# A change to a kernel

A Trainium2 kernel in Tile. Each change is traced through the code before it is run; then its result is given, and at the end why.

## The reference

~~~python
import jax, jax.numpy as jnp
from jax import lax
import numpy as np
D_MODEL = 1024
BATCH = 1
SEQ = 1024
DEPTH = 1
N_META = 16
GLA_HEADS = 4
GLA_DK = D_MODEL // 2
GLA_DV = D_MODEL
GLA_DKH = GLA_DK // GLA_HEADS
GLA_DVH = GLA_DV // GLA_HEADS
GLA_RANK = 16
GATE_TAU = 16.0
CHUNK = 64
META_PAD = CHUNK - N_META
CONF_CH = D_MODEL
CONF_K = 31
D_FF = 2816
FFN_K = 3
IN_WIDTHS = (GLA_DK, GLA_DK, GLA_DV, GLA_DV, GLA_RANK, 2 * CONF_CH, D_MODEL, D_MODEL)
N_IN = sum(IN_WIDTHS)
RMS_EPS = 1e-6
LN_EPS = 1e-5
kernel_name = "gla_conformer_gated_hybrid_block"
def split_points(widths):
    pts, acc = [], 0
    for w in widths[:-1]:
        acc += w
        pts.append(acc)
    return pts
def rms_norm(x, g):
    xf = x.astype(jnp.float32)
    y = xf * lax.rsqrt(jnp.mean(xf * xf, axis=-1, keepdims=True) + RMS_EPS)
    return (y * g.astype(jnp.float32)).astype(x.dtype)
def layer_norm(x, g, b):
    xf = x.astype(jnp.float32)
    mu = jnp.mean(xf, axis=-1, keepdims=True)
    var = jnp.mean(jnp.square(xf - mu), axis=-1, keepdims=True)
    y = (xf - mu) * lax.rsqrt(var + LN_EPS)
    return (y * g.astype(jnp.float32) + b.astype(jnp.float32)).astype(x.dtype)
def causal_dwconv(x, w, b):
    K, C = w.shape
    out = lax.conv_general_dilated(
        x, w[:, None, :].astype(x.dtype), window_strides=(1,), padding=[(K - 1, 0)],
        dimension_numbers=("NWC", "WIO", "NWC"), feature_group_count=C)
    return out + b.astype(x.dtype)
def gla_chunked(q, k, v, log_a):
    out_dtype = v.dtype
    q, k, v, log_a = (t.astype(jnp.float32) for t in (q, k, v, log_a))
    B, H, T, dk = q.shape
    dv = v.shape[-1]
    n = T // CHUNK
    def to_chunks(t):
        return jnp.moveaxis(t.reshape(B, H, n, CHUNK, t.shape[-1]), 2, 0)
    qc, kc, vc, ac = (to_chunks(t) for t in (q, k, v, log_a))
    mask = jnp.tril(jnp.ones((CHUNK, CHUNK), dtype=bool))[:, :, None]
    def step(S, inp):
        qi, ki, vi, ai = inp
        b = jnp.cumsum(ai, axis=-2)
        b_last = b[..., -1:, :]
        o_inter = jnp.einsum('bhck,bhkv->bhcv', qi * jnp.exp(b), S)
        diff = b[..., :, None, :] - b[..., None, :, :]
        decay = jnp.where(mask, jnp.exp(jnp.where(mask, diff, 0.0)), 0.0)
        scores = jnp.einsum('bhik,bhjk,bhijk->bhij', qi, ki, decay)
        o = o_inter + jnp.einsum('bhij,bhjv->bhiv', scores, vi)
        S_new = S * jnp.exp(b_last)[..., 0, :, None] + jnp.einsum(
            'bhck,bhcv->bhkv', ki * jnp.exp(b_last - b), vi)
        return S_new, o
    S0 = jnp.zeros((B, H, dk, dv), jnp.float32)
    _, oc = lax.scan(step, S0, (qc, kc, vc, ac))
    return jnp.moveaxis(oc, 0, 2).reshape(B, H, T, dv).astype(out_dtype)
def setup_inputs(seed: int = 0) -> dict:
    key = jax.random.key(seed)
    ks = jax.random.split(key, 24)
    nrm = lambda k, shape, s: jax.random.normal(k, shape, jnp.float32) * s
    return {
        "x": nrm(ks[0], (BATCH, SEQ, D_MODEL), 1.0),
        "meta_tokens": nrm(ks[1], (N_META, D_MODEL), 1.0),
        "norm_mix_g": 1.0 + nrm(ks[2], (DEPTH, D_MODEL), 0.02),
        "w_in": nrm(ks[3], (DEPTH, D_MODEL, N_IN), D_MODEL ** -0.5),
        "w_alpha_up": nrm(ks[4], (DEPTH, GLA_RANK, GLA_DK), GLA_RANK ** -0.5),
        "b_alpha": nrm(ks[5], (DEPTH, GLA_DK), 0.1),
        "gla_norm_g": 1.0 + nrm(ks[6], (DEPTH, GLA_DV), 0.02),
        "w_gla_o": nrm(ks[7], (DEPTH, GLA_DV, D_MODEL), GLA_DV ** -0.5),
        "conf_dw_w": nrm(ks[8], (DEPTH, CONF_K, CONF_CH), CONF_K ** -0.5),
        "conf_dw_b": nrm(ks[9], (DEPTH, CONF_CH), 0.02),
        "conf_ln_g": 1.0 + nrm(ks[10], (DEPTH, CONF_CH), 0.02),
        "conf_ln_b": nrm(ks[11], (DEPTH, CONF_CH), 0.02),
        "w_conf_o": nrm(ks[12], (DEPTH, CONF_CH, D_MODEL), CONF_CH ** -0.5),
        "w_out": nrm(ks[13], (DEPTH, D_MODEL, D_MODEL), D_MODEL ** -0.5),
        "norm_ffn_g": 1.0 + nrm(ks[14], (DEPTH, D_MODEL), 0.02),
        "w_up": nrm(ks[15], (DEPTH, D_MODEL, 2 * D_FF), D_MODEL ** -0.5),
        "ffn_dw_w": nrm(ks[16], (DEPTH, FFN_K, D_FF), FFN_K ** -0.5),
        "ffn_dw_b": nrm(ks[17], (DEPTH, D_FF), 0.02),
        "w_down": nrm(ks[18], (DEPTH, D_FF, D_MODEL), D_FF ** -0.5),
        "final_norm_g": 1.0 + nrm(ks[19], (D_MODEL,), 0.02),
    }
def reference(x, meta_tokens, norm_mix_g, w_in, w_alpha_up, b_alpha, gla_norm_g, w_gla_o,
              conf_dw_w, conf_dw_b, conf_ln_g, conf_ln_b, w_conf_o, w_out, norm_ffn_g,
              w_up, ffn_dw_w, ffn_dw_b, w_down, final_norm_g):
    B, S, D = x.shape
    L = S + N_META
    meta = jnp.broadcast_to(meta_tokens[None].astype(x.dtype), (B, N_META, D))
    h = jnp.concatenate([meta, x], axis=1)
    pts = split_points(IN_WIDTHS)
    seq_pad = [(0, 0), (0, 0), (META_PAD, 0), (0, 0)]
    def heads(t):
        return t.reshape(B, L, GLA_HEADS, -1).transpose(0, 2, 1, 3)
    for l in range(DEPTH):
        u = rms_norm(h, norm_mix_g[l])
        proj = u @ w_in[l]
        q, k, v, r, a_lr, c_in, g_gla, g_conf = jnp.split(proj, pts, axis=-1)
        log_a = jax.nn.log_sigmoid(
            (a_lr @ w_alpha_up[l] + b_alpha[l]).astype(jnp.float32)) / GATE_TAU
        qh = jnp.pad(heads(q) * (GLA_DKH ** -0.5), seq_pad)
        kh = jnp.pad(heads(k), seq_pad)
        vh = jnp.pad(heads(v), seq_pad)
        ah = jnp.pad(heads(log_a), seq_pad)
        o = gla_chunked(qh, kh, vh, ah)[:, :, META_PAD:]
        o = rms_norm(o.transpose(0, 2, 1, 3), gla_norm_g[l].reshape(GLA_HEADS, GLA_DVH))
        o = o.reshape(B, L, GLA_DV) * jax.nn.silu(r)
        br_gla = o @ w_gla_o[l]
        c1, c2 = jnp.split(c_in, 2, axis=-1)
        c = c1 * jax.nn.sigmoid(c2)
        c = causal_dwconv(c, conf_dw_w[l], conf_dw_b[l])
        c = layer_norm(c, conf_ln_g[l], conf_ln_b[l])
        br_conf = jax.nn.silu(c) @ w_conf_o[l]
        merged = jax.nn.sigmoid(g_gla) * br_gla + jax.nn.sigmoid(g_conf) * br_conf
        h = h + merged @ w_out[l]
        u = rms_norm(h, norm_ffn_g[l])
        a, bv = jnp.split(u @ w_up[l], 2, axis=-1)
        a = causal_dwconv(a, ffn_dw_w[l], ffn_dw_b[l])
        h = h + (jax.nn.silu(a) * bv) @ w_down[l]
    h = rms_norm(h, final_norm_g)
    return h[:, N_META:]
_drawn_inputs = setup_inputs
def setup_inputs(seed=0):
    import zlib
    import numpy as np
    out = dict(_drawn_inputs(seed))
    spreads = {}
    factors = {'norm_mix_g': 3.497,
     'b_alpha': 3.729,
     'gla_norm_g': 8.0,
     'conf_dw_b': 19.407,
     'conf_ln_g': 59.064,
     'conf_ln_b': 64.0,
     'norm_ffn_g': 12.124,
     'ffn_dw_b': 16.78,
     'final_norm_g': 8.046}
    for name, (base, spread) in spreads.items():
        noise = np.random.default_rng([zlib.crc32(name.encode()), seed]).standard_normal(out[name].shape)
        drawn = base * np.exp(spread * noise) if base else spread * noise
        out[name] = __import__('jax').numpy.asarray(drawn.astype(out[name].dtype))
    for name, factor in factors.items():
        out[name] = (out[name] * factor).astype(out[name].dtype)
    return out
~~~

## The kernel

This version passes the check below. Parts that the changes do not touch are left out, as marked.

~~~python
from collections import deque
from contextlib import ExitStack
import numpy as np
import concourse.bass as bass
import concourse.tile as tile
from concourse import mybir
from concourse.masks import make_identity
F32 = mybir.dt.float32
F32R = mybir.dt.float32r
U8 = mybir.dt.uint8
AF = mybir.ActivationFunctionType
ALU = mybir.AluOpType
P = 128
D = 1024
KT = D // P
SEQ = 1024
META = 16
L = SEQ + META
T0 = META - 2
LQ = L - T0
HEADS = 4
DVH = 256
CH = 128
NCH = SEQ // CH
TAU = 16.0
CONV_K = 31
DFF = 2816
FT = DFF // P
G = 2
RMS_EPS = 1e-6
LN_EPS = 1e-5
NSLOT = 34
SLOT = 1040
HA = 520
QA = HA // 2
CHUNKS_A = [(i * QA, QA) for i in range(4)]
CHUNKS_L = [(0, 348), (348, 346), (694, 346)]
HT = 516
QT = HT // 2
HEADS_UP = 4
HEADS_A = 4
CHUNKS_H = [(0, QT), (QT, QT), (HT, QT), (HT + QT, LQ - HT - QT)]
CHUNKS_Q = [(0, 342), (342, 342), (684, 342)]
BANDS = [64, 32, 16]
FINE = [8, 4, 2, 1]
PV = {}
_o = 0
for _n, _w in [("mix_g", KT), ("b_alpha", HEADS), ("gla_g", KT), ("dw_w", KT * CONV_K), ("dw_b", KT),
               ("ln_g", KT), ("ln_b", KT), ("ffn_g", KT), ("fdw_w", FT * 3), ("fdw_b", FT), ("fin_g", KT)]:
    PV[_n] = _o
    _o += _w
NPV = _o
def level_masks():
    m = np.zeros((P, len(FINE), CH), np.float32)
    j, i = np.arange(P)[:, None], np.arange(P)[None, :]
    for n, s in enumerate(FINE):
        m[:, n] = (j // (2 * s) == i // (2 * s)) & (j % (2 * s) < s) & (i % (2 * s) >= s)
    return m.reshape(P, -1)
def build(ctx, tc, xT, w_mix, w_o3, w_up, w_dn, w_au, pvec, masks, outT):
    nc = tc.nc
    V, S, PO, PE = nc.vector, nc.scalar, nc.gpsimd, nc.tensor
    cst = ctx.enter_context(tc.tile_pool(name="cst", bufs=1))
    slots = ctx.enter_context(tc.tile_pool(name="slots", bufs=NSLOT))
    wraw = ctx.enter_context(tc.tile_pool(name="wraw", bufs=3))
    wspl = ctx.enter_context(tc.tile_pool(name="wspl", bufs=4))
    sm = ctx.enter_context(tc.tile_pool(name="sm", bufs=2))
    uid = [0]
    banks = {}
    def open_banks(**pools):
        if "stack" in banks:
            banks["stack"].close()
            banks.clear()
        banks["stack"] = ExitStack()
        for name, (bufs, width) in pools.items():
            uid[0] += 1
            pool = tc.tile_pool(name=f"{name}_{uid[0]}", bufs=bufs, space=bass.MemoryType.PSUM)
            banks[name] = (banks["stack"].enter_context(pool), width)
    dr = ctx.enter_context(tc.tile_pool(name="dr", bufs=1, space=bass.MemoryType.DRAM))
    def slot(dt=F32, nm="s"):
        uid[0] += 1
        return slots.tile([P, SLOT], dt, tag="slot", name=f"{nm}_{uid[0]}")
    def bank(name):
        uid[0] += 1
        pool, width = banks[name]
        return pool.tile([P, width], F32, tag=name, name=f"{name}_{uid[0]}")
    def psum():
        return bank("prod")[:, :512] if "prod" in banks else bank("mm")
    def psumg():
        return bank("prod")[:, :512] if "prod" in banks else bank("g")
    open_banks(mm=(4, 512), g=(4, 512))
    def small(shape, tag, dt=F32, bufs=None):
        uid[0] += 1
        return sm.tile(shape, dt, tag=tag, name=f"{tag}_{uid[0]}", bufs=bufs)
    def tmp512():
        return small([P, HA], "t512", bufs=5)
    pv = cst.tile([P, NPV], F32, name="pv")
    ones = cst.tile([P, P], F32, name="ones")
    V.memset(ones, 1.0 / D)
    ident = cst.tile([P, P], F32, name="ident")
    make_identity(nc, ident)
    msk = cst.tile([P, len(FINE) * CH], U8, name="msk")
    Pt = cst.tile([P, SEQ], F32, name="Pt")
    PO.memset(Pt, 0.0)
    wau = cst.tile([P, 512], F32R, name="wau")
    nhalf = cst.tile([P, NCH + 1], F32, name="nhalf")
    V.memset(nhalf, -0.5)
    nba = cst.tile([P, HEADS], F32, name="nba")
    def pcol(name, i):
        return pv[:, PV[name] + i : PV[name] + i + 1]
    epsr = cst.tile([P, 1], F32, name="epsr")
    V.memset(epsr, RMS_EPS)
    epsl = cst.tile([P, 1], F32, name="epsl")
    V.memset(epsl, LN_EPS)
    def exp_ln_tables():
        tc.keep_in_program_order(S.preload_act_table_set("natural_log_exp_and_others"))
    def load_alpha(src):
        with tc.high_priority(offset=10000):
            raw = wraw.tile([P, 1024], F32, tag="raw", name="wr_a")
            hl = wspl.tile([P, 1024], F32R, tag="hi", name="wh_a")
            nc.sync.dma_start(raw, src)
            S.activation(hl, raw, AF.Copy)
            lo, full = (t.rearrange("p (k n) -> p k n", n=P)[:, :, 96:112] for t in (hl, raw))
            V.tensor_tensor(lo, full, lo.bitcast(F32), op=ALU.subtract)
        return hl, None
    def pin(ins):
        if rate["pinned"]:
            tc.keep_in_program_order(ins)
    def load_raw(src):
        uid[0] += 1
        raw = wraw.tile([P, 1024], F32, tag="raw", name=f"wr_{uid[0]}")[:, : src.shape[-1]]
        nc.sync.dma_start(raw, src)
        return raw
    def weight_pair(n):
        uid[0] += 1
        hi = wspl.tile([P, 1024], F32R, tag="hi", name=f"wh_{uid[0]}")[:, :n]
        lo = wspl.tile([P, 1024], F32R, tag="lo", name=f"wl_{uid[0]}")[:, :n]
        return hi, lo
    def split_w(raw, eng=None):
        hi, lo = weight_pair(raw.shape[-1])
        pin(S.activation(hi, raw, AF.Copy))
        (eng or V).tensor_tensor(lo, raw, hi.bitcast(F32), op=ALU.subtract)
        return hi, lo
    def split_from(src, raw):
        hi, lo = weight_pair(raw.shape[-1])
        pin(S.activation(lo, raw, AF.Copy, scale=-1.0))
        pin(S.activation(hi, raw, AF.Copy))
        nc.gpsimd.dma_start(lo, src, accum_op=ALU.add)
        return hi, lo
    def load_w(src, by_dma=False, ahead=4000):
        with tc.high_priority(offset=ahead):
            raw = load_raw(src)
            return split_from(src, raw) if by_dma else split_w(raw)
    def mm3(out, whi, wlo, pairs, cols, first=True, last=True):
        n = len(pairs)
        c0, c1 = cols
        if wlo is None:
            for k, (wk, (hi, lo)) in enumerate(pairs):
                PE.matmul(out, whi[:, wk], hi[:, c0:c1], start=first and k == 0, stop=False)
                PE.matmul(out, whi[:, wk], lo[:, c0:c1], start=False, stop=last and k == n - 1)
            return
        for k, (wk, (hi, lo)) in enumerate(pairs):
            PE.matmul(out, whi[:, wk], hi[:, c0:c1], start=first and k == 0, stop=False)
            PE.matmul(out, whi[:, wk], lo[:, c0:c1], start=False, stop=False)
            PE.matmul(out, wlo[:, wk], hi[:, c0:c1], start=False, stop=last and k == n - 1)
    def operand(t, n=2 * HT, eng=None):
        hi, lo = slot(F32R, "oph"), slot(F32R, "opl")
        split(t[:, :n], hi[:, :n], lo[:, :n], eng)
        return hi, lo
    def block(w, act, chunks, off, evac, mid=None):
        whi, wlo = w
        if mid:
            pts = [psum()[:, :n] for _, n in chunks]
            for k in range(KT):
                for (c0, n), pt in zip(chunks, pts):
                    mm3(pt, whi, wlo, [(slice(k * P, (k + 1) * P), act[k])], (off + c0, off + c0 + n), k == 0, k == KT - 1)
            rate["pinned"] = True
            mid()
            for (c0, n), pt in zip(chunks, pts):
                pin(evac(pt, c0, n))
            rate["pinned"] = False
            return
        pairs = [(slice(k * P, (k + 1) * P), act[k]) for k in range(KT)]
        for c0, n in chunks:
            pt = psum()
            mm3(pt[:, :n], whi, wlo, pairs, (off + c0, off + c0 + n))
            evac(pt[:, :n], c0, n)
            tick()
    def ublocks(items):
        ws = [next_w() for _ in items]
        for c0, n in CHUNKS_A:
            for (whi, wlo), (off, evac) in zip(ws, items):
                s0 = max(c0, off)
                m = c0 + n - s0
                pt = psum()[:, :m]
                for k in range(KT):
                    a0 = (k % 2) * HA + s0 % HA
                    mm3(pt, whi, wlo, [(slice(k * P, (k + 1) * P), uop[c0 // HA][k // 2])], (a0, a0 + m),
                        k == 0, k == KT - 1)
                evac(pt, s0 - off, m)
    def split(src, hi, lo, eng=None):
        pin(S.activation(hi, src, AF.Copy))
        (eng or V).tensor_tensor(lo, src, hi.bitcast(F32), op=ALU.subtract)
    def rsqrt_from(pt, out, n, eps, tmp):
        ms, a, _ = tmp
        V.tensor_scalar(ms, pt, eps, None, op0=ALU.add)
        S.activation(a, ms, AF.Ln)
        S.activation(a, a, AF.Exp, scale=-0.5)
        V.tensor_tensor(out, a, a, op=ALU.mult)
        V.scalar_tensor_tensor(out, out, -0.5, ms, op0=ALU.mult, op1=ALU.mult)
        V.scalar_tensor_tensor(out, out, 1.5, a, op0=ALU.add, op1=ALU.mult)
    def chunk_tmps(n):
        return [tmp512()[:, :n] for i in range(2)] + [None]
    conv_q, gla_q, ln_q = deque(), deque(), deque()
    rate = {"conv": 0.0, "gla": 0.0, "ln": 0.0, "conv_due": 0.0, "gla_due": 0.0, "ln_due": 0.0, "ahead": 10000, "pinned": False}
    active = []
    def step(q):
        if q is gla_q:
            if not active:
                active.append(q.popleft())
            done = next(active[0], None)
            if done is None:
                active.pop(0)
            else:
                active.append(active.pop(0))
                if done == 2 and q:
                    active.append(q.popleft())
            return
        while q:
            if next(q[0], None) is not None:
                return
            q.popleft()
    def pending(q):
        return q or (q is gla_q and active)
    def tick():
        for name, q in (("gla", gla_q), ("conv", conv_q), ("ln", ln_q)):
            rate[name + "_due"] = min(rate[name + "_due"] + rate[name], 64.0) if pending(q) else 0.0
            while rate[name + "_due"] >= 1.0 and pending(q):
                step(q)
                rate[name + "_due"] -= 1.0
    def drain(q):
        while pending(q):
            step(q)
    def pair(t, h):
        return t[:, : 2 * h].rearrange("p (e t) -> p e t", t=h)
    exp_ln_tables()
    xs = [[slot(nm="x") for _ in range(KT // 2)] for _ in range(2)]
    uop = [[(slot(F32R, "uh"), slot(F32R, "ul")) for _ in range(KT // 2)] for _ in range(2)]
    for ci, (c0, n) in enumerate(CHUNKS_A):
        hf, t0 = c0 // HA, c0 % HA
        with tc.high_priority(offset=(20000, 9500, 9250, 9000)[ci]):
            for k in range(KT):
                nc.sync.dma_start(pair(xs[hf][k // 2], HA)[:, k % 2, t0 : t0 + n], xT[k, :, c0 : c0 + n])
        if ci == 0:
            nc.scalar.dma_start(pv, pvec)
    for c0, n in CHUNKS_A:
        hf, t0 = c0 // HA, c0 % HA
        pt = psumg()
        for j in range(KT // 2):
            xa, xb = (pair(xs[hf][j], HA)[:, e, t0 : t0 + n] for e in range(2))
            sa, sb = tmp512(), tmp512()
            S.activation(sa[:, :n], xa, AF.Square)
            if c0:
                S.activation(sb[:, :n], xb, AF.Square)
            else:
                V.tensor_tensor(sb[:, :n], xb, xb, op=ALU.mult)
            V.tensor_tensor(sa[:, :n], sa[:, :n], sb[:, :n], op=ALU.add)
            PE.matmul(pt[:, :n], ones, sa[:, :n], start=(j == 0), stop=(j == KT // 2 - 1))
        rs = tmp512()
        rsqrt_from(pt[:, :n], rs[:, :n], n, RMS_EPS, chunk_tmps(n))
        for k in range(KT):
            xc = pair(xs[hf][k // 2], HA)[:, k % 2, t0 : t0 + n]
            V.scalar_tensor_tensor(xc, xc, pcol("mix_g", k), rs[:, :n], op0=ALU.mult, op1=ALU.mult)
            hi, lo = (pair(t, HA)[:, k % 2, t0 : t0 + n] for t in uop[hf][k // 2])
            split(xc, hi, lo, PO if k % 2 else V)
    NB_A, NB_Q, NB_K, NB_V, NB_R, NB_C1, NB_C2, NB_G, NB_H = 0, 1, 5, 9, 17, 25, 33, 41, 49
    seq = [w_mix[i] for i in (NB_A, NB_Q, NB_K)]
    w_alpha = seq[0]
    seq += [w_o3[8 + i] for i in range(8)] + [w_o3[i] for i in range(8)]
    seq += [w_o3[16 + i] for _ in range(2) for i in range(8)]
    wq = deque()
    wpos = [0]
    def prefetch(n):
        while wpos[0] < len(seq) and len(wq) < n:
            src = seq[wpos[0]]
            wq.append(load_alpha(src) if src is w_alpha else load_w(src, wpos[0] < 3, rate["ahead"]))
            wpos[0] += 1
    def next_w(ahead=1):
        prefetch(ahead + 1)
        return wq.popleft()
    def spool(nm, n, count=KT, dt=F32):
        return [dr.tile([P, n], dt, name=f"{nm}_d{i}") for i in range(count)]
    y_d, ys_d, og_d, gg_d, gc_d, sr_d, br_d = (spool(nm, LQ) for nm in ("y", "ys", "og", "gg", "gc", "sr", "br"))
    c_d, v_d = spool("c", L), spool("v", L)
    q_d, k_d = spool("q", LQ, HEADS), spool("k", L, HEADS)
    a_d = spool("a", L, 1, F32R)[0]
    ysum_d = spool("ysum", LQ, 1)[0]
    a_sb = slot(F32R, "a")
    def ev_a(pt, c0, n):
        sl = slice(c0, c0 + n)
        S.activation(a_sb[:, sl], pt, AF.Copy)
        V.tensor_tensor(a_sb[32:48, sl], pt[32:48], a_sb[32:48, sl].bitcast(F32), op=ALU.subtract)
    def copy_ev(dst, scale=1.0):
        return lambda pt, c0, n: S.activation(dst[:, c0 : c0 + n], pt, AF.Copy, scale=scale)
    q, k = slot(nm="q"), slot(nm="k")
    ublocks([(0, ev_a), (T0, copy_ev(q, float(P) ** -0.5)), (0, copy_ev(k))])
    nc.gpsimd.dma_start(a_d, a_sb[:, :L])
    nc.sync.dma_start(q_d[0], q[:, :LQ])
    nc.sync.dma_start(k_d[0], k[:, :L])
    rate["pinned"] = True
    wraw_a = slot(nm="wau")
    nc.sync.dma_start(wraw_a[:, :512], w_au)
    pin(S.activation(wau, wraw_a[:, :512], AF.Copy))
    V.tensor_tensor(wau[64:80, :], wraw_a[64:80, :512], wau[64:80, :].bitcast(F32), op=ALU.subtract)
    mraw = slot(nm="mraw")
    nc.sync.dma_start(mraw[:, : len(FINE) * CH], masks)
    pin(V.tensor_copy(msk, mraw[:, : len(FINE) * CH]))
    V.tensor_scalar(nba, pv[:, PV["b_alpha"] : PV["b_alpha"] + HEADS], -1.0, None, op0=ALU.mult)
    rate["pinned"] = False
    def log_alpha(h):
        a_sb = slot(F32R, "a")
        nc.gpsimd.dma_start(a_sb[:, :L], a_d)
        r = slot(nm="r")
        l = slot(nm="l")
        nb = slot(nm="nb")
        for c0, n in CHUNKS_L:
            pt = psumg()
            PE.matmul(pt[:, :n], wau[:, h * P : (h + 1) * P], a_sb[:, c0 : c0 + n], start=True, stop=True)
            S.activation(r[:, c0 : c0 + n], pt[:, :n], AF.Relu, bias=nba[:, h : h + 1], scale=-1.0)
            S.activation(l[:, c0 : c0 + n], pt[:, :n], AF.Abs, bias=pcol("b_alpha", h))
        S.activation(l[:, :L], l[:, :L], AF.Exp, scale=-1.0)
        S.activation(l[:, :L], l[:, :L], AF.Ln, bias=1.0)
        for c0, n in [(0, META)] + [(META + i * CH, CH) for i in range(NCH)]:
            V.tensor_tensor_scan(nb[:, c0 : c0 + n], r[:, c0 : c0 + n], l[:, c0 : c0 + n], initial=0.0,
                                 op0=ALU.add, op1=ALU.add)
        return nb
    def conv(i):
        c = slot(nm="c")
        nc.sync.dma_start(c[:, :L], c_d[i])
        yield 1
        y = slot(nm="y")
        taps = [META] + [j for j in range(CONV_K) if j != META]
        for j in taps:
            o = max(META - j, 0)
            src, dst, wcol = c[:, j + o - META : j - META + LQ], y[:, o:LQ], pcol("dw_w", i * CONV_K + j)
            if j == META:
                V.tensor_scalar(dst, src, wcol, pcol("dw_b", i), op0=ALU.mult, op1=ALU.add)
            else:
                V.scalar_tensor_tensor(dst, src, wcol, dst, op0=ALU.mult, op1=ALU.add)
            yield 1
        nc.sync.dma_start(y_d[i], y[:, :LQ])
        nc.gpsimd.dma_start(ysum_d, y[:, :LQ], **({"accum_op": ALU.add} if i else {}))
        yield 1
    def gla(h):
        q, k = reload(q_d[h], "q"), reload(k_d[h], "k")
        nb = log_alpha(h)
        yield 1
        vt = [reload(v_d[2 * h + d], "vT") for d in range(2)]
        yield 1
        kx = k[:, META : META + SEQ]
        qx = q[:, 1 : 1 + SEQ]
        nx = nb[:, META : META + SEQ]
        np_ = nb[:, META - 1 : META - 1 + SEQ]
        vtok = [slot(nm="vt"), slot(nm="vt")]
        vmeta = small([16, DVH], "vmeta", bufs=1)
        pt = psumg()
        for d in range(2):
            PE.transpose(pt[:16, d * P : (d + 1) * P], vt[d][:, :META], ident)
        S.activation(vmeta, pt[:16, :DVH], AF.Copy)
        for c2 in range(4):
            pt = psumg()
            for e in range(2):
                for d in range(2):
                    t0 = META + (2 * c2 + e) * CH
                    PE.transpose(pt[:, e * DVH + d * P : e * DVH + (d + 1) * P], vt[d][:, t0 : t0 + CH], ident)
            S.activation(vtok[c2 // 2][:, (c2 % 2) * 512 : (c2 % 2) * 512 + 512], pt, AF.Copy)
            yield 1
        def vc(c):
            return vtok[c // 4][:, (c % 4) * DVH : (c % 4 + 1) * DVH]
        nx3 = nx.rearrange("p (c t) -> p c t", t=CH)
        dec = small([P, NCH], "dec")
        S.activation(dec, nx3[:, :, CH - 1 : CH].rearrange("p c t -> p (c t)"), AF.Exp, scale=-1.0 / TAU)
        kd = slot(nm="kd")
        kd3 = kd[:, :SEQ].rearrange("p (c t) -> p c t", t=CH)
        V.tensor_tensor(kd3, nx3[:, :, CH - 1 : CH].broadcast_to([P, NCH, CH]), nx3, op=ALU.subtract)
        S.activation(kd[:, :SEQ], kd[:, :SEQ], AF.Exp, scale=-1.0 / TAU)
        V.tensor_tensor(kd[:, :SEQ], kd[:, :SEQ], kx, op=ALU.mult)
        km = small([P, 32], "km", bufs=1)
# ... lines 388 to 396 left out
        def level(s):
# ... lines 398 to 401 left out
            E = slot(nm="E")
# ... lines 403 to 427 left out
        def right(t, s):
            return t.rearrange("p (b t) -> p b t", t=2 * s)[:, :, s : 2 * s]
        def fine(n, s, lt, rt):
            pt = psumg()
            half = CH // 2
            for c in range(NCH):
                sl = slice(c * CH, (c + 1) * CH)
                PE.matmul(pt[:, c * half : (c + 1) * half].rearrange("p (b t) -> p b t", t=s), lt[:, sl],
                          right(rt[:, sl], s), start=True, stop=True)
            mk = right(msk[:, n * CH : (n + 1) * CH], s).rearrange("p (o b) t -> p o b t", o=1)
            V.copy_predicated(
                Pc.rearrange("p c (b t) -> p c b t", t=2 * s)[:, :, :, s : 2 * s],
                mk.broadcast_to([P, NCH, half // s, s]),
                pt.rearrange("p (c b t) -> p c b t", t=s, b=half // s))
# ... lines 442 to 488 left out
        sr = [reload(sr_d[2 * h + d], "sr") for d in range(2)]
# ... lines 490 to 492 left out
        def advance(c):
            kv_ps = psumg()
            PE.matmul(kv_ps[:, :DVH], kdT[:, c * CH : (c + 1) * CH], vc(c), start=True, stop=True)
            st2 = small([P, DVH], "st", bufs=4)
            V.scalar_tensor_tensor(st2, sts[-1], dec[:, c : c + 1], kv_ps[:, :DVH], op0=ALU.mult, op1=ALU.add)
            sts.append(st2)
        def output(c):
            op = psumg()
            PE.matmul(op[:, :DVH], qd[:, c * CH : (c + 1) * CH], sts[c], start=True, stop=False)
            PE.matmul(op[:, :DVH], Pt[:, c * CH : (c + 1) * CH], vc(c), start=False, stop=True)
            oc = o[c // 4][:, (c % 4) * DVH : (c % 4 + 1) * DVH]
            S.activation(oc, op[:, :DVH], AF.Copy)
            junk = tmp512()[:, :DVH]
            S.activation(junk, op[:, :DVH], AF.Square, accum_out=ss[:, c : c + 1])
# ... lines 507 to 542 left out
    def layer_norm():
        m, ysum = slot(nm="mean"), reload(ysum_d, "ysum")
        for _ in range(16):
            yield 1
        for c0, n in CHUNKS_Q:
# ... lines 548 to 552 left out
        for i in range(KT):
            y = reload(y_d[i], "yr")
            V.tensor_tensor(y[:, :LQ], y[:, :LQ], m[:, :LQ], op=ALU.subtract)
            nc.sync.dma_start(y_d[i], y[:, :LQ])
            S.activation(y[:, :LQ], y[:, :LQ], AF.Square)
            if i:
                V.tensor_tensor(total[:, :LQ], total[:, :LQ], y[:, :LQ], op=ALU.add)
            else:
                V.tensor_copy(total[:, :LQ], y[:, :LQ])
            yield 1
        exp_ln_tables()
        for c0, n in CHUNKS_Q:
            pt = psumg()
            PE.matmul(pt[:, :n], ones, total[:, c0 : c0 + n], start=True, stop=True)
            rsqrt_from(pt[:, :n], m[:, c0 : c0 + n], n, LN_EPS, chunk_tmps(n))
            yield 1
        for i in range(KT):
            y = reload(y_d[i], "yr")
            V.tensor_tensor(y[:, :LQ], y[:, :LQ], m[:, :LQ], op=ALU.mult)
            S.activation(y[:, :LQ], y[:, :LQ], AF.Silu, bias=pcol("ln_b", i), scale=pcol("ln_g", i))
            nc.sync.dma_start(ys_d[i], y[:, :LQ])
            yield 1
    def reload(src, nm):
        t = slot(nm=nm)
        nc.sync.dma_start(t[:, : src.shape[-1]], src)
        return t
    def unit_weights(src1, src2, ahead, full, by_dma):
        with tc.high_priority(offset=ahead):
            r1, r2 = load_raw(src1), load_raw(src2)
            w1 = None
            if full:
                w1 = split_from(src1, r1) if by_dma else split_w(r1)
            a11, a12, a21, a22 = r1[:, :512], r1[:, 512:], r2[:, :512], r2[:, 512:]
            s1, s2 = Pt[:, 512:], Pt[:, :512]
            PO.tensor_tensor(s1, a21, a22, op=ALU.add)
            PO.tensor_tensor(s2, s1, a11, op=ALU.subtract)
            PO.tensor_tensor(a11, a11, a21, op=ALU.subtract)
            PO.tensor_tensor(a12, a12, s2, op=ALU.subtract)
            if by_dma:
                w21 = split_w(Pt, PO)
                w34 = split_from(r1, r1)
                return w1, w21, w34, split_from(src2[:, 512:], a22)
            if full:
                w21, w34 = split_w(Pt), split_w(r1, PO)
            else:
                w34, w21 = split_w(r1), split_w(Pt)
            return w1, w21, w34, split_w(a22)
    def product(w, c0, op, h, onto=None, more=False):
        pt = bank("prod") if onto is None else onto
        whi, wlo = w
        for q in range(2):
            out = pt[:, q * 512 : q * 512 + h // 2]
            for k in range(4):
                hi, lo = op[k // 2]
                a0 = (k % 2) * h + q * h // 2
                wk = slice(c0 + k * P, c0 + (k + 1) * P)
                for x, y, n in ((whi, hi, 0), (whi, lo, 1), (wlo, hi, 2)):
                    PE.matmul(out, x[:, wk], y[:, a0 : a0 + h // 2], start=onto is None and k == n == 0,
                              stop=k == 3 and n == 2, skip_group_check=more or onto is not None)
        tick()
        return pt
    def unit_parts(h):
        def sums(pt):
            return pt.rearrange("p (q t) -> p q t", t=512)[:, :, : h // 2]
        def halves(t):
            return t[:, :h].rearrange("p (q t) -> p q t", t=h // 2)
        return sums, halves
    def unit_head(w1, ops, h):
        sums, halves = unit_parts(h)
        a = slot(nm="fa")
        p1 = halves(a[:, h:])
        S.activation(p1, sums(product(w1, 0, ops["B11"], h)), AF.Copy)
        V.tensor_tensor(halves(a), sums(product(w1, 512, ops["B21"], h)), p1, op=ALU.add)
        return p1, a
    def unit_products(ws, head, ops, h):
        w1, w21, w34, w2 = ws
        sums, halves = unit_parts(h)
        b = slot(nm="fb")
        b0, b1 = halves(b), halves(b[:, h:])
        if head:
            p1, a = head
            p3 = sums(product(w34, 512, ops["B22"], h))
            p5 = sums(product(w21, 512, ops[1], h))
            p7 = sums(product(w34, 0, ops[3], h))
            V.tensor_tensor(p1, sums(product(w21, 0, ops[2], h)), p1, op=ALU.add)
            V.tensor_tensor(b0, p7, p1, op=ALU.add)
            V.tensor_tensor(p1, p5, p1, op=ALU.add)
            V.tensor_tensor(b1, p5, b0, op=ALU.add)
            V.tensor_tensor(p1, p3, p1, op=ALU.add)
            V.tensor_tensor(b0, sums(product(w2, 0, ops[4], h)), b0, op=ALU.add)
            return a, b
        a = slot(nm="fa")
        a0, a1 = halves(a), halves(a[:, h:])
        chain = product(w1, 0, ops["B11"], h, more=True)
        S.activation(a1, sums(chain), AF.Copy)
        V.tensor_tensor(a0, sums(product(w1, 512, ops["B21"], h)), a1, op=ALU.add)
        product(w21, 0, ops[2], h, chain, more=True)
        S.activation(a1, sums(chain), AF.Copy)
        twin = product(w21, 512, ops[1], h, more=True)
        S.activation(b1, sums(twin), AF.Copy)
        product(w34, 0, ops[3], h, chain)
        S.activation(b0, sums(chain), AF.Copy)
        V.tensor_tensor(b1, b1, b0, op=ALU.add)
        product(w34, 512, ops["B22"], h, twin)
        V.tensor_tensor(a1, sums(twin), a1, op=ALU.add)
        V.tensor_tensor(b0, sums(product(w2, 0, ops[4], h)), b0, op=ALU.add)
        return a, b
    def differences(un, ops, h):
        w = slice(0, 2 * h)
        def minus(eng, out, x, y):
            eng.tensor_tensor(out[:, w], x[:, w], y[:, w], op=ALU.subtract)
        def made(name, x, y, eng=None):
            ops[name] = [operand(x, 2 * h), operand(y, 2 * h, eng)]
        (p0, p1, q0, q1), (r0, r1, t0, t1) = un
        minus(V, p0, r0, p0)
        if "B22" not in ops:
            ops["B22"] = [operand(t0, 2 * h)]
        minus(V, p1, r1, p1)
        if len(ops["B22"]) < 2:
            ops["B22"].append(operand(t1, 2 * h))
        minus(PO, r0, t0, r0)
        made(1, p0, p1)
        minus(PO, r1, t1, r1)
        minus(V, p0, t0, p0)
        minus(V, p1, t1, p1)
        made(3, r0, r1, PO)
        made(2, p0, p1, PO)
        minus(V, q0, q0, p0)
        minus(V, q1, q1, p1)
        made(4, q0, q1, PO)
    def split_all(raws):
        out = []
        def part(c0, n):
            for j, raw in enumerate(raws):
                if not c0:
                    out.append((slot(F32R, "sh"), slot(F32R, "sl")))
                hi, lo = out[j]
                split(raw[:, c0 : c0 + n], hi[:, c0 : c0 + n], lo[:, c0 : c0 + n])
        def rest():
            for c0, n in CHUNKS_Q[1:]:
                part(c0, n)
        return out, lambda: part(*CHUNKS_Q[0]), rest
    open_banks(prod=(4, 1024))
    C, GATE, QK, VAL, R = range(5)
    units = [u for i in range(8) for u in ((C, i, NB_C2 + i, NB_C1 + i), (GATE, i, NB_G + i, NB_H + i))]
    units += [(QK, h, NB_Q + h, NB_K + h) for h in range(1, HEADS)]
    units += [(VAL, h, NB_V + 2 * h, NB_V + 2 * h + 1) for h in range(HEADS)]
    units += [(R, h, NB_R + 2 * h, NB_R + 2 * h + 1) for h in range(HEADS)]
    def done(kind, i, a, b):
        if kind == C:
            S.activation(a[:, :L], a[:, :L], AF.Sigmoid)
            V.tensor_tensor(b[:, :L], b[:, :L], a[:, :L], op=ALU.mult)
            nc.sync.dma_start(c_d[i], b[:, :L])
            conv_q.append(conv(i))
            if i == KT - 1:
                conv_q.append(layer_norm())
        elif kind == GATE:
            for t, d in ((a, gg_d), (b, gc_d)):
                S.activation(t[:, T0:L], t[:, T0:L], AF.Sigmoid)
                nc.sync.dma_start(d[i], t[:, T0:L])
        elif kind == QK:
            S.activation(a[:, T0:L], a[:, T0:L], AF.Copy, scale=float(P) ** -0.5)
            nc.sync.dma_start(q_d[i], a[:, T0:L])
            nc.sync.dma_start(k_d[i], b[:, :L])
        else:
            for e, t in enumerate((a, b)):
                if kind == R:
                    S.activation(t[:, T0:L], t[:, T0:L], AF.Silu)
                    nc.sync.dma_start(sr_d[2 * i + e], t[:, T0:L])
                else:
                    nc.sync.dma_start(v_d[2 * i + e], t[:, :L])
    def weights_a(f):
        return unit_weights(w_mix[units[f][2]], w_mix[units[f][3]], 0 if f < 2 else 4000, f >= HEADS_A, True)
    ops = {"B11": uop[0][:2], "B21": uop[0][2:], "B22": uop[1][2:]}
    heads = [unit_head(load_w(w_mix[units[f][2]], True), ops, HA) for f in range(HEADS_A)]
    ws = [weights_a(0)]
    differences(xs, ops, HA)
    ws.append(weights_a(1))
    rate["conv"] = 1.9
    for f, (kind, i, _, _) in enumerate(units):
        if 0 < f < len(units) - 1:
            ws.append(weights_a(f + 1))
        done(kind, i, *unit_products(ws.pop(0), heads.pop(0) if heads else None, ops, HA))
    drain(conv_q)
    rate["conv"] = 0.0
    V.memset(Pt, 0.0)
    open_banks(mm=(4, 512), g=(4, 512))
    prefetch(2)
    cfp = [operand(reload(ys_d[i], "ys"), LQ) for i in range(KT)]
    gla_q.extend(gla(h) for h in range(HEADS))
    rate["gla"] = 5.8
    for i in range(KT):
        if i == KT - 2:
            drain(gla_q)
        if i == KT - 1:
            ogr = [reload(og_d[j], "ogr") for j in range(KT)]
            ogp, ogp_first, ogp_rest = split_all(ogr)
        gc = reload(gc_d[i], "gc")
        block(next_w(), cfp, CHUNKS_Q if i == KT - 1 else CHUNKS_H, 0,
              lambda pt, c0, n: V.tensor_tensor(gc[:, c0 : c0 + n], pt, gc[:, c0 : c0 + n], op=ALU.mult),
              ogp_first if i == KT - 1 else None)
        nc.sync.dma_start(br_d[i], gc[:, :LQ])
    rate["pinned"] = True
    ogp_rest()
    open_banks(prod=(4, 1024))
    mg = [[], []]
    for i in range(KT):
        rate["ahead"] = 4000 if i else 0
        rate["pinned"] = i == 0
        gg, br = reload(gg_d[i], "gg"), reload(br_d[i], "br")
        if i % 2 == 0:
            for half in mg:
                half.append((slot(F32R, "mh"), slot(F32R, "ml")))
        def ev(pt, c0, n):
            sl = slice(c0, c0 + n)
            d0 = (i % 2) * HT + c0 % HT
            hi, lo = mg[c0 // HT][i // 2]
            V.tensor_tensor(gg[:, sl], pt, gg[:, sl], op=ALU.mult)
            V.tensor_tensor(gg[:, sl], gg[:, sl], br[:, sl], op=ALU.add)
            split(gg[:, sl], hi[:, d0 : d0 + n], lo[:, d0 : d0 + n])
        block(next_w(), ogp, CHUNKS_H, 0, ev)
    def pair_cols(t, c0, n):
        return t[:, : 2 * HT].rearrange("p (k t) -> p k t", t=HT)[:, :, c0 : c0 + n]
    h1_d = [dr.tile([P, LQ], F32, name=f"h1_d{i}") for i in range(KT)]
# ... lines 777 to 782 left out
        for (c0, n), sq in zip(chunks, sums):
# ... lines 784 to 824 left out
    act_d = [dr.tile([P, 2 * SEQ], F32, name=f"act_d{j}") for j in range(FT // 2)]
    def unit_tail(f, a, b, y):
        V.tensor_scalar(y[:, :SEQ], a[:, 0:SEQ], pcol("fdw_w", 3 * f), pcol("fdw_b", f), op0=ALU.mult, op1=ALU.add)
        for j in (1, 2):
            V.scalar_tensor_tensor(y[:, :SEQ], a[:, j : j + SEQ], pcol("fdw_w", 3 * f + j), y[:, :SEQ],
                                   op0=ALU.mult, op1=ALU.add)
        S.activation(y[:, :SEQ], y[:, :SEQ], AF.Silu)
        V.tensor_tensor(y[:, :SEQ], y[:, :SEQ], b[:, 2 : 2 + SEQ], op=ALU.mult)
        (nc.gpsimd if f == FT - 1 else nc.sync).dma_start(act_d[f // 2][:, f % 2 * SEQ : (f % 2 + 1) * SEQ], y[:, :SEQ])
        return y
    ops = {"B11": B11, "B21": B21}
    def weights_up(f):
        return unit_weights(w_up[f], w_up[FT + f], 0 if f < 2 else 4000, f >= HEADS_UP, False)
    heads = [unit_head(load_w(w_up[0]), ops, HT)]
    for _ in due:
        pass
    heads += [unit_head(load_w(w_up[f]), ops, HT) for f in range(1, HEADS_UP)]
    ws = [weights_up(0)]
    differences(un, ops, HT)
    ws.append(weights_up(1))
    for f in range(FT):
        if 0 < f < FT - 1:
            ws.append(weights_up(f + 1))
        w = ws.pop(0)
        if f == FT - 1:
            heads.append(unit_head(w[0], ops, HT))
        done = unit_products(w, heads.pop(0) if heads else None, ops, HT)
        if f < FT - 1:
            last_y = unit_tail(f, *done, slot(nm="fy"))
    def load_act(hf, j):
        raw = slot(nm="ar")
        src = act_d[j].rearrange("p (e t) -> p e t", t=SEQ)[:, :, hf * 512 : (hf + 1) * 512]
        nc.gpsimd.dma_start(raw[:, :1024].rearrange("p (e t) -> p e t", t=512), src)
        return operand(raw, 1024, PO if hf == 0 and j in (8, 9) else V)
    on_pool = (1, 4)
    pieces = [(0, 8), (8, 16), (16, FT)]
    groups = [(0, 1), (2, 3), (4, 5), (6,), (7,)]
    seq[:] = [w_dn[n][:, a * P : b * P] for _ in range(2) for ns in groups for a, b in pieces for n in ns]
    wpos[0] = 3
    seq[:0] = [None] * 3
    def finish(hf, c0, cn, h2, pt):
        rs = tmp512()[:, :cn]
        rsqrt_from(pt, rs, cn, RMS_EPS, chunk_tmps(cn))
        yield 1
        for m in range(KT):
            h = h2[m // 2][:, (m % 2) * 512 + c0 : (m % 2) * 512 + c0 + cn]
            if m in on_pool:
                PO.tensor_tensor(h, h, rs, op=ALU.mult)
            else:
                V.scalar_tensor_tensor(h, h, pcol("fin_g", m), rs, op0=ALU.mult, op1=ALU.mult)
            if m % 2:
                t0 = hf * 512 + c0
                src = h2[m // 2][:, :1024].rearrange("p (e t) -> p e t", t=512)[:, :, c0 : c0 + cn]
                (nc.sync if m % 4 == 1 else nc.scalar).dma_start(
                    outT[m - 1 : m + 1, :, t0 : t0 + cn].rearrange("e p t -> p e t"), src)
            yield 1
    rate["ahead"], rate["pinned"] = 0, True
    acts = []
    for j in range(FT // 2):
        if j == FT // 2 - 1:
            hi, lo = slot(F32R, "oph"), slot(F32R, "opl")
            for e, y in enumerate((last_y, unit_tail(FT - 1, *done, slot(nm="fy")))):
                h = slice(e * 512, (e + 1) * 512)
                split(y[:, :512], hi[:, h], lo[:, h])
            acts.append((hi, lo))
            break
        acts.append(load_act(0, j))
        if j in (1, 5, 9):
            prefetch(len(wq) + 1)
# ... lines 894 to 903 left out
        def column(n):
            return h2[n // 2][:, (n % 2) * 512 : (n % 2) * 512 + 512]
        def rows(pt, n, piece, w, c0, cn):
            for f in range(*pieces[piece]):
                a0 = (f % 2) * 512 + c0
                mm3(pt, w[0], w[1], [(slice(f % 8 * P, (f % 8 + 1) * P), acts[f // 2])], (a0, a0 + cn),
                    f == 0, f == FT - 1)
# ... lines 911 to 948 left out
        for _ in due:
            pass
        due = finish(hf, *chunks[-1], h2, stats[-1])
    for _ in due:
        pass
    banks["stack"].close()
def blocks(w):
    k, n = w.shape
    return w.reshape(k // P, P, n // P, P).transpose(2, 1, 0, 3).reshape(n // P, P, k)
def kernel(**inputs):
# ... lines 959 to 969 left out
    w_mix = blocks(np.concatenate([wa, w_in[:, :3072], w_in[:, 3088:]], axis=1))
# ... lines 971 to 983 left out
    args = [nc.dram_tensor(f"in_{k}", v.shape, mybir.dt.from_np(v.dtype), kind="ExternalInput").ap()
            for k, v in arrays.items()]
    outT = nc.dram_tensor("outT", (KT, P, SEQ), F32, kind="ExternalOutput").ap()
# ... lines 987 to 992 left out
~~~

## The check

Each version is built for the chip and then run in the instruction-level simulator with its race detector on. The run must end, and the outputs must be finite and agree with the reference within bounds. A version can fail by a data race, a semaphore race, a deadlock, NaN or inf, wrong values, a read of memory that it has not written, or a refusal by the build. The simulator fills memory that was never written with NaN and refuses most reads of bytes that still belong to an earlier tile. Tile gives a tile its slot at its first write; tiles of one tag take their slots in the order in which the code first writes them, while other ready work may be reordered; a deadlock over slots is found when the kernel is built.

## Change 1, to the kernel above

~~~diff
--- before.py
+++ after.py
@@ -29,7 +29,7 @@
 G = 2
 RMS_EPS = 1e-6
 LN_EPS = 1e-5
-NSLOT = 34
+NSLOT = 35
 SLOT = 1040
 HA = 520
 QA = HA // 2
@@ -62,7 +62,7 @@
     cst = ctx.enter_context(tc.tile_pool(name="cst", bufs=1))
     slots = ctx.enter_context(tc.tile_pool(name="slots", bufs=NSLOT))
     wraw = ctx.enter_context(tc.tile_pool(name="wraw", bufs=3))
-    wspl = ctx.enter_context(tc.tile_pool(name="wspl", bufs=4))
+    wspl = ctx.enter_context(tc.tile_pool(name="wspl", bufs=3))
     sm = ctx.enter_context(tc.tile_pool(name="sm", bufs=2))
     uid = [0]
     banks = {}
@@ -185,8 +185,8 @@
             mm3(pt[:, :n], whi, wlo, pairs, (off + c0, off + c0 + n))
             evac(pt[:, :n], c0, n)
             tick()
-    def ublocks(items):
-        ws = [next_w() for _ in items]
+    def ublocks(items, ahead=1):
+        ws = [next_w(ahead) for _ in items]
         for c0, n in CHUNKS_A:
             for (whi, wlo), (off, evac) in zip(ws, items):
                 s0 = max(c0, off)
@@ -197,6 +197,20 @@
                     mm3(pt, whi, wlo, [(slice(k * P, (k + 1) * P), uop[c0 // HA][k // 2])], (a0, a0 + m),
                         k == 0, k == KT - 1)
                 evac(pt, s0 - off, m)
+                tick()
+    def ublock_last(off, evac, mid):
+        whi, wlo = next_w()
+        spans = [(c0, max(c0, off), c0 + QA - max(c0, off)) for c0, _ in CHUNKS_A]
+        pts = [psum()[:, :m] for _, _, m in spans]
+        for k in range(KT):
+            for (c0, s0, m), pt in zip(spans, pts):
+                a0 = (k % 2) * HA + s0 % HA
+                mm3(pt, whi, wlo, [(slice(k * P, (k + 1) * P), uop[c0 // HA][k // 2])], (a0, a0 + m), k == 0, k == KT - 1)
+        rate["pinned"] = True
+        mid()
+        for (_, s0, m), pt in zip(spans, pts):
+            pin(evac(pt, s0 - off, m))
+        rate["pinned"] = False
     def split(src, hi, lo, eng=None):
         pin(S.activation(hi, src, AF.Copy))
         (eng or V).tensor_tensor(lo, src, hi.bitcast(F32), op=ALU.subtract)
@@ -273,7 +287,10 @@
             hi, lo = (pair(t, HA)[:, k % 2, t0 : t0 + n] for t in uop[hf][k // 2])
             split(xc, hi, lo, PO if k % 2 else V)
     NB_A, NB_Q, NB_K, NB_V, NB_R, NB_C1, NB_C2, NB_G, NB_H = 0, 1, 5, 9, 17, 25, 33, 41, 49
-    seq = [w_mix[i] for i in (NB_A, NB_Q, NB_K)]
+    FIRST = [NB_A, NB_Q, NB_K, NB_V, NB_V + 1]
+    LATER = [n + i for h in range(1, HEADS) for n, i in ((NB_Q, h), (NB_K, h), (NB_V, 2 * h), (NB_V, 2 * h + 1))]
+    LATER += [n + i for i in (6, 7) for n in (NB_G, NB_H)]
+    seq = [w_mix[i] for i in FIRST + LATER]
     w_alpha = seq[0]
     seq += [w_o3[8 + i] for i in range(8)] + [w_o3[i] for i in range(8)]
     seq += [w_o3[16 + i] for _ in range(2) for i in range(8)]
@@ -282,7 +299,7 @@
     def prefetch(n):
         while wpos[0] < len(seq) and len(wq) < n:
             src = seq[wpos[0]]
-            wq.append(load_alpha(src) if src is w_alpha else load_w(src, wpos[0] < 3, rate["ahead"]))
+            wq.append(load_alpha(src) if src is w_alpha else load_w(src, wpos[0] < len(FIRST + LATER), rate["ahead"]))
             wpos[0] += 1
     def next_w(ahead=1):
         prefetch(ahead + 1)
@@ -306,6 +323,9 @@
     nc.gpsimd.dma_start(a_d, a_sb[:, :L])
     nc.sync.dma_start(q_d[0], q[:, :LQ])
     nc.sync.dma_start(k_d[0], k[:, :L])
+    u_d = spool("u", L, 2)
+    for e in range(2):
+        nc.sync.dma_start(u_d[e], xs[1][e][:, :L])
     rate["pinned"] = True
     wraw_a = slot(nm="wau")
     nc.sync.dma_start(wraw_a[:, :512], w_au)
@@ -350,11 +370,8 @@
         nc.sync.dma_start(y_d[i], y[:, :LQ])
         nc.gpsimd.dma_start(ysum_d, y[:, :LQ], **({"accum_op": ALU.add} if i else {}))
         yield 1
-    def gla(h):
-        q, k = reload(q_d[h], "q"), reload(k_d[h], "k")
+    def gla(h, q, k, vt):
         nb = log_alpha(h)
-        yield 1
-        vt = [reload(v_d[2 * h + d], "vT") for d in range(2)]
         yield 1
         kx = k[:, META : META + SEQ]
         qx = q[:, 1 : 1 + SEQ]
@@ -581,7 +598,7 @@
             r1, r2 = load_raw(src1), load_raw(src2)
             w1 = None
             if full:
-                w1 = split_from(src1, r1) if by_dma else split_w(r1)
+                w1 = split_w(r1)
             a11, a12, a21, a22 = r1[:, :512], r1[:, 512:], r2[:, :512], r2[:, 512:]
             s1, s2 = Pt[:, 512:], Pt[:, :512]
             PO.tensor_tensor(s1, a21, a22, op=ALU.add)
@@ -692,11 +709,15 @@
             for c0, n in CHUNKS_Q[1:]:
                 part(c0, n)
         return out, lambda: part(*CHUNKS_Q[0]), rest
+    vt = [slot(nm="vT"), slot(nm="vT")]
+    ublocks([(0, copy_ev(vt[0]))])
+    ublocks([(0, copy_ev(vt[1]))], 0)
+    for d in range(2):
+        nc.sync.dma_start(v_d[d], vt[d][:, :L])
     open_banks(prod=(4, 1024))
-    C, GATE, QK, VAL, R = range(5)
+    C, GATE, R = range(3)
     units = [u for i in range(8) for u in ((C, i, NB_C2 + i, NB_C1 + i), (GATE, i, NB_G + i, NB_H + i))]
-    units += [(QK, h, NB_Q + h, NB_K + h) for h in range(1, HEADS)]
-    units += [(VAL, h, NB_V + 2 * h, NB_V + 2 * h + 1) for h in range(HEADS)]
+    units = [u for u in units if u[:2] not in ((GATE, 6), (GATE, 7))]
     units += [(R, h, NB_R + 2 * h, NB_R + 2 * h + 1) for h in range(HEADS)]
     def done(kind, i, a, b):
         if kind == C:
@@ -710,17 +731,10 @@
             for t, d in ((a, gg_d), (b, gc_d)):
                 S.activation(t[:, T0:L], t[:, T0:L], AF.Sigmoid)
                 nc.sync.dma_start(d[i], t[:, T0:L])
-        elif kind == QK:
-            S.activation(a[:, T0:L], a[:, T0:L], AF.Copy, scale=float(P) ** -0.5)
-            nc.sync.dma_start(q_d[i], a[:, T0:L])
-            nc.sync.dma_start(k_d[i], b[:, :L])
         else:
             for e, t in enumerate((a, b)):
-                if kind == R:
-                    S.activation(t[:, T0:L], t[:, T0:L], AF.Silu)
-                    nc.sync.dma_start(sr_d[2 * i + e], t[:, T0:L])
-                else:
-                    nc.sync.dma_start(v_d[2 * i + e], t[:, :L])
+                S.activation(t[:, T0:L], t[:, T0:L], AF.Silu)
+                nc.sync.dma_start(sr_d[2 * i + e], t[:, T0:L])
     def weights_a(f):
         return unit_weights(w_mix[units[f][2]], w_mix[units[f][3]], 0 if f < 2 else 4000, f >= HEADS_A, True)
     ops = {"B11": uop[0][:2], "B21": uop[0][2:], "B22": uop[1][2:]}
@@ -733,22 +747,43 @@
         if 0 < f < len(units) - 1:
             ws.append(weights_a(f + 1))
         done(kind, i, *unit_products(ws.pop(0), heads.pop(0) if heads else None, ops, HA))
-    drain(conv_q)
-    rate["conv"] = 0.0
     V.memset(Pt, 0.0)
     open_banks(mm=(4, 512), g=(4, 512))
-    prefetch(2)
-    cfp = [operand(reload(ys_d[i], "ys"), LQ) for i in range(KT)]
-    gla_q.extend(gla(h) for h in range(HEADS))
-    rate["gla"] = 5.8
+    rate["conv"], rate["gla"] = 1.0, 2.1
+    q, k, vt = reload(q_d[0], "q"), reload(k_d[0], "k"), [reload(v_d[d], "vT") for d in range(2)]
+    uop[1][:2] = [operand(reload(u_d[e], "x"), L) for e in range(2)]
+    gla_q.append(gla(0, q, k, vt))
+    for h in range(1, HEADS):
+        q, k, vt = slot(nm="q"), slot(nm="k"), [slot(nm="vT")]
+        items = [(T0, copy_ev(q, float(P) ** -0.5)), (0, copy_ev(k)), (0, copy_ev(vt[0]))]
+        if h == 1:
+            ublocks(items)
+        else:
+            for item in items:
+                ublocks([item])
+        vt.append(slot(nm="vT"))
+        ublocks([(0, copy_ev(vt[1]))])
+        gla_q.append(gla(h, q, k, vt))
+    def ev_gate(dst):
+        return lambda pt, c0, n: S.activation(dst[:, c0 : c0 + n], pt, AF.Sigmoid)
+    for e, d in enumerate((gg_d[6], gc_d[6], gg_d[7], gc_d[7])):
+        gate = slot(nm="gate")
+        if e < 3:
+            ublocks([(T0, ev_gate(gate))])
+        else:
+            drain(gla_q)
+            drain(conv_q)
+            cfp, cfp_first, cfp_rest = split_all([reload(ys_d[j], "ys") for j in range(KT)])
+            ublock_last(T0, ev_gate(gate), cfp_first)
+        nc.sync.dma_start(d, gate[:, :LQ])
+    rate["pinned"] = True
+    cfp_rest()
+    rate["pinned"] = False
     for i in range(KT):
-        if i == KT - 2:
-            drain(gla_q)
         if i == KT - 1:
-            ogr = [reload(og_d[j], "ogr") for j in range(KT)]
-            ogp, ogp_first, ogp_rest = split_all(ogr)
+            ogp, ogp_first, ogp_rest = split_all([reload(og_d[j], "ogr") for j in range(KT)])
         gc = reload(gc_d[i], "gc")
-        block(next_w(), cfp, CHUNKS_Q if i == KT - 1 else CHUNKS_H, 0,
+        block(next_w(), cfp, CHUNKS_Q, 0,
               lambda pt, c0, n: V.tensor_tensor(gc[:, c0 : c0 + n], pt, gc[:, c0 : c0 + n], op=ALU.mult),
               ogp_first if i == KT - 1 else None)
         nc.sync.dma_start(br_d[i], gc[:, :LQ])
@@ -860,8 +895,8 @@
     pieces = [(0, 8), (8, 16), (16, FT)]
     groups = [(0, 1), (2, 3), (4, 5), (6,), (7,)]
     seq[:] = [w_dn[n][:, a * P : b * P] for _ in range(2) for ns in groups for a, b in pieces for n in ns]
-    wpos[0] = 3
-    seq[:0] = [None] * 3
+    wpos[0] = len(FIRST + LATER)
+    seq[:0] = [None] * wpos[0]
     def finish(hf, c0, cn, h2, pt):
         rs = tmp512()[:, :cn]
         rsqrt_from(pt, rs, cn, RMS_EPS, chunk_tmps(cn))
~~~

### Trace

1. The hunks, in order.
   - `NSLOT` 34 to 35: tag "slot", 1040 fp32 per slot.
   - `wspl` bufs 4 to 3: tags "hi" and "lo", 4096 B each.
   - `ublocks` gains `ahead` and a `tick()` per chunk.
   - New `ublock_last`: four "mm" tiles, then `mid()`, then pinned evacuations.
   - `seq` becomes `FIRST + LATER`, 5 + 16 = 21 entries; the `by_dma` test follows.
   - `u_d`: DRAM copies of `xs[1][0]` and `xs[1][1]`.
   - `gla` takes `q, k, vt` as arguments.
   - `w1` in `unit_weights` always uses `split_w`.
   - Value blocks 0 and 1 go before the "prod" banks open.
   - The QK and VAL units and GATE 6, 7 leave `units`.
   - The middle is rebuilt: conv and gla advance under `ublocks`, and `cfp` comes from `split_all`.
   - The `cfp` blocks use `CHUNKS_Q`.
   - `wpos[0]` restarts at 21.

2. Space. One more slot costs 4160 B per partition. One fewer buffer of "hi" and of "lo" frees 8192 B. The total falls by 4032 B.

3. Three weight pairs: can the first `ublocks` hang? Its three `next_w(1)` calls load A, Q, K and V, since each call runs `prefetch(2)`. `load_alpha` takes only a "hi", so the "hi" order is A, Q, K, V and the "lo" order is Q, K, V. The fourth "hi" waits for A's last matmul. Those matmuls need A, Q, K, `uop` and banks, none of which needs V. The split is not pinned here, so ready ScalarE work can pass it. For h = 1 the same pattern loads Q1, K1, V2, V3, and V3 waits for Q1's last chunk. No cycle forms.

4. Three pairs in the unit stages. A full unit writes w1, w21, w34, w2 in that order, so w2 takes the buffer of w1. In the headless path of `unit_products` both w1 products come first and need nothing from w2, so w1 frees. A unit with a head writes three pairs. In the up stage's last unit, `unit_head(w[0], ops, HT)` precedes the remaining products and frees w1 likewise. In the down stage the three prefetches at j = 1, 5, 9 fill three buffers. How later ones interleave is in left-out lines and is not guessed at.

5. `w1 = split_w(r1)` when `full`. ScalarE writes hi from r1, and VectorE forms r1 - hi in lo. The later in-place `PO.tensor_tensor(a11, a11, a21, ...)` overwrites r1, a write after reads that Tile orders. All operands are in SBUF, so GpSimd touches no PSUM.

6. Weight order against consumers. `wq` holds V after the first `ublocks`. The vt[0] call loads V+1 and pops V; the vt[1] call with `ahead` 0 runs `prefetch(1)`, loads nothing and pops V+1. The queue enters the unit stage empty. Later, h = 1 pops Q1, K1, V2, V3; h = 2 pops Q2, K2, V4, V5; h = 3 pops Q3, K3, V6, V7. Then G6, H6, G7, H7 match `(gg_d[6], gc_d[6], gg_d[7], gc_d[7])`. The next entry is `w_o3[8]`, which the `cfp` blocks expect. The reset places 21 `None` entries ahead of the `w_dn` list and starts at 21, so no `None` is loaded.

7. Does `uop` still hold the normalised input in the middle stage? `uop[0]` and `uop[1][2:]` are in `ops` and never overwritten; their tiles stay live because later matmuls read them. `uop[1][:2]` is rebuilt: `u_d[e]` is written from `xs[1][e][:, :L]` after the norm loop scaled it and before `differences` changes it by `minus(PO, r0, t0, r0)`. The DMA's read precedes that write in code, so the dependency is tracked. L is 1040 = 2 * HA, so `operand(..., L)` covers both halves. The layout matches the index `(k % 2) * HA + s0 % HA`.

8. Extents. With off 14, chunk 0 has s0 = 14, m = 246, written at column 0; chunk 1 starts at 246; the last covers 766 to 1025. That is 1026 = `LQ`. With off 0 the four 260s give 1040. In the printed lines `gla` reads q 1 to 1024, k 16 to 1039 and v from 0, all written. Scaling of q is kept by `copy_ev(q, float(P) ** -0.5)`.

9. `ublock_last` and PSUM. "mm" has 4 banks and four tiles are asked for, each at most 260 fp32 wide. Each is its own bank, so start flags of one group cannot clear another's bits; the Trainium skill's PSUM page makes clearing per bank and quadrant. For their banks the matmuls wait only for earlier, unpinned evacuations. `mid` pins splits ahead of the evacuations: does it block them? The eight ys reloads are requested while 16 `uop` slots are held, 24 in all. The 16 new operands may then need `uop` slots, which free after matmuls that do not wait for ScalarE. Then 8 + 16 + 1 gate = 25 fit in 35.

10. Producers moved. `V.memset(Pt, 0.0)` follows the last `unit_weights` use and precedes any gla. `layer_norm` can now run with "mm"/"g" banks, and `psumg` handles both. `sr_d` is written by the R units before the first gla. Both `drain` calls precede the ys reloads, so `ys_d` is complete, and `og_d` is reloaded after all gla work. gate and `gc_d` stores precede their reloads. Removed unit kinds leave `q_d[1:]`, `k_d[1:]` and `v_d[2:]` without writers, and no printed line reads them now.

11. Slots in the middle stage. `uop` holds 16. The old stage held 16 in `cfp`, one gc, and overlapping heads within 34. Now a conv (c, y) may be live, and up to four slots are filled for the next head before it starts. Rate 2.1 gives about 34 steps per four blocks, so heads should finish about as fast as new ones are filled. The full count needs `level` and other left-out lines, so it cannot be closed. `layer_norm` comes only after the last conv and may fall in the drain, after gla has ended.

12. `tick()` in the early `ublocks` meets empty queues and sets the dues to 0. Names `q`, `k`, `vt` are passed as arguments, and `copy_ev` binds its destination, so rebinding does no harm. `CHUNKS_Q` sums to 1026.

13. Weighing. Indices, weight order, extents, banks and producers all agree. The riskiest new access is the matmul reading rebuilt `uop[1][:2]`, closed by the `u_d` store placed before `differences`. The remaining doubt is a slot deadlock in the mixed middle stage, possible but not shown. The forecast is that it passes.

Verdict before the run: it passes the check (chance of passing: 77 in 100).

### Result

The version passed the check.

## Why change 1 passed

A near version produced NaN or inf:

~~~text
NonfiniteError: sr_d4_431 has 131328 nan elements, 100%
~~~

From that version to this one:

~~~diff
--- before.py
+++ after.py
@@ -290,5 +290,5 @@
     FIRST = [NB_A, NB_Q, NB_K, NB_V, NB_V + 1]
     LATER = [n + i for h in range(1, HEADS) for n, i in ((NB_Q, h), (NB_K, h), (NB_V, 2 * h), (NB_V, 2 * h + 1))]
-    LATER += [NB_R + i for i in range(4, 8)]
+    LATER += [n + i for i in (6, 7) for n in (NB_G, NB_H)]
     seq = [w_mix[i] for i in FIRST + LATER]
     w_alpha = seq[0]
@@ -718,5 +718,6 @@
     C, GATE, R = range(3)
     units = [u for i in range(8) for u in ((C, i, NB_C2 + i, NB_C1 + i), (GATE, i, NB_G + i, NB_H + i))]
-    units += [(R, h, NB_R + 2 * h, NB_R + 2 * h + 1) for h in range(2)]
+    units = [u for u in units if u[:2] not in ((GATE, 6), (GATE, 7))]
+    units += [(R, h, NB_R + 2 * h, NB_R + 2 * h + 1) for h in range(HEADS)]
     def done(kind, i, a, b):
         if kind == C:
@@ -764,16 +765,16 @@
         ublocks([(0, copy_ev(vt[1]))])
         gla_q.append(gla(h, q, k, vt))
-    def ev_r(dst):
-        return lambda pt, c0, n: S.activation(dst[:, c0 : c0 + n], pt, AF.Silu)
-    for i in range(4, KT):
-        sr = slot(nm="sr")
-        if i < KT - 1:
-            ublocks([(T0, ev_r(sr))])
+    def ev_gate(dst):
+        return lambda pt, c0, n: S.activation(dst[:, c0 : c0 + n], pt, AF.Sigmoid)
+    for e, d in enumerate((gg_d[6], gc_d[6], gg_d[7], gc_d[7])):
+        gate = slot(nm="gate")
+        if e < 3:
+            ublocks([(T0, ev_gate(gate))])
         else:
             drain(gla_q)
             drain(conv_q)
             cfp, cfp_first, cfp_rest = split_all([reload(ys_d[j], "ys") for j in range(KT)])
-            ublock_last(T0, ev_r(sr), cfp_first)
-        nc.sync.dma_start(sr_d[i], sr[:, :LQ])
+            ublock_last(T0, ev_gate(gate), cfp_first)
+        nc.sync.dma_start(d, gate[:, :LQ])
     rate["pinned"] = True
     cfp_rest()
~~~

The change keeps `gla` running through ticks inside `ublocks`, so everything a head reads must be stored before its generator reaches the read. The easiest place to break is `sr = [reload(sr_d[2 * h + d], "sr") for d in range(2)]`. The line `units += [(R, h, NB_R + 2 * h, NB_R + 2 * h + 1) for h in range(HEADS)]` stores all eight `sr_d` tiles before the first `gla_q.append`.

The near version ran the R units only for `range(2)`, so `sr_d[0]` to `sr_d[3]`. It stored `sr_d[4]` to `sr_d[7]` from late blocks, after all heads were queued. Head 2 reads `sr_d[4]`. Its reload was evidently issued by a tick before `nc.sync.dma_start(sr_d[i], sr[:, :LQ])` was written, so no dependency could hold it back. The message fits: 128 * 1026 = 131328 elements, the whole tile, 100% NaN. `sr_d[7]` was late on any count, because `drain(gla_q)` preceded its block.

Gates suit the late position: `gg_d` and `gc_d` are reloaded only in the merge and `cfp` loops, after the last gate store. The rule is from the code: a read written ahead of the only producer of its tile has no dependency to hold it back, and here it sees unwritten memory. The NaN is from the message.

On a chip. No chip run of this version is shown, and a pass in the simulator leaves that open.

The trace in hindsight. The forecast was right. Step 10 decided it: "`sr_d` is written by the R units before the first gla", and the gate stores precede their reloads. One phrase there is false: "`V.memset(Pt, 0.0)` follows the last `unit_weights` use". `weights_up` calls `unit_weights` later; the memset follows the last use by `weights_a`, which is what the heads need. Step 9's 25 slots leave out the 16 of `uop`, which its own text lets free; all together are 41 against 35. Its matmuls "that do not wait for ScalarE" do wait for it, through the split of their weights and the earlier evacuations; what they do not wait for is the pinned work of `mid`. The result settles the open slot count of step 11 for this build, and the down-stage interleaving of step 4; both rested on left-out lines.

To carry over. When producer blocks are moved behind generators that ticks or a drain advance, check for each DRAM tile that its store is written before the generator can reach its reload; outputs read after the drain can move late, as the gates here.
